# A change to a kernel

A Trainium2 kernel in raw Bass. Each change is traced through the code before it is run; then its result is given, and at the end why.

## The inputs

From the reference program:

~~~python
D_MODEL = 1024
BATCH = 1
SEQ = 256
DEPTH = 2
N_MIXERS = 2
N_CONV = (DEPTH + 1) // 2
N_NSA = DEPTH // 2
CONV_WIDTH = 31
HEAD_DIM = 64
N_HEADS = D_MODEL // HEAD_DIM
N_KV = 4
GROUP = N_HEADS // N_KV
CMP_BLOCK = 32
CMP_STRIDE = 16
CMP_HIDDEN = 256
SLC_BLOCK = 64
N_SEL = 16
WINDOW = 512
Q_BLOCK = 32
ROPE_THETA = 10000.0
NSA_IN = N_HEADS * HEAD_DIM + 6 * N_KV * HEAD_DIM + 3 * N_HEADS
N_GROUPS = 4
EXPERTS_PER_GROUP = 8
N_EXPERTS = N_GROUPS * EXPERTS_PER_GROUP
EXPERT_TOPK = 2
D_EXPERT = 512
EXPERT_BLOCK = 256
PLE_DIM = 256
EPS = 1e-6
NEG = -1e30
kernel_name = "hybrid_conv_nsa_hmoe_ple"
_drawn_inputs = setup_inputs
def setup_inputs(seed: int = 0) -> dict:
    key = jax.random.key(seed)
    ks = iter(jax.random.split(key, 40))
    D, F = D_MODEL, D_EXPERT
    def nrm(shape, fan_in):
        return jax.random.normal(next(ks), shape, jnp.float32) * (fan_in ** -0.5)
    def gain(shape):
        return 1.0 + 0.02 * jax.random.normal(next(ks), shape, jnp.float32)
    def small(shape, s=0.02):
        return s * jax.random.normal(next(ks), shape, jnp.float32)
    x = jax.random.normal(next(ks), (BATCH, SEQ, D), jnp.float32)
    p = jax.random.normal(next(ks), (DEPTH, BATCH, SEQ, PLE_DIM), jnp.float32)
    offset = jax.random.randint(next(ks), (BATCH, 1), 0, 1024, dtype=jnp.int32)
    positions = (offset + jnp.arange(SEQ, dtype=jnp.int32)[None, :]).astype(jnp.int32)
    return {
        "x": x, "p": p, "positions": positions,
        "g_mix": gain((DEPTH, D)), "g_ffn": gain((DEPTH, D)), "g_ple": gain((DEPTH, D)),
        "conv_w_pw1": nrm((N_CONV, D, 2 * D), D), "conv_b_pw1": small((N_CONV, 2 * D)),
        "conv_w_dw": nrm((N_CONV, CONV_WIDTH, D), CONV_WIDTH), "conv_b_dw": small((N_CONV, D)),
        "conv_ln_g": gain((N_CONV, D)), "conv_ln_b": small((N_CONV, D)),
        "conv_w_pw2": nrm((N_CONV, D, D), D), "conv_b_pw2": small((N_CONV, D)),
        "nsa_w_in": nrm((N_NSA, D, NSA_IN), D),
        "nsa_q_norm": gain((N_NSA, HEAD_DIM)), "nsa_k_norm": gain((N_NSA, 3, HEAD_DIM)),
        "nsa_cmp_pe": small((N_NSA, 2, CMP_BLOCK, HEAD_DIM), 0.1),
        "nsa_cmp_w1": nrm((N_NSA, 2, CMP_BLOCK * HEAD_DIM, CMP_HIDDEN), CMP_BLOCK * HEAD_DIM),
        "nsa_cmp_w2": nrm((N_NSA, 2, CMP_HIDDEN, HEAD_DIM), CMP_HIDDEN),
        "nsa_w_out": nrm((N_NSA, N_HEADS * HEAD_DIM, D), N_HEADS * HEAD_DIM),
        "moe_w_rg": nrm((DEPTH, D, N_GROUPS), D), "moe_b_rg": small((DEPTH, N_GROUPS), 0.01),
        "moe_w_re": nrm((DEPTH, D, N_EXPERTS), D), "moe_b_re": small((DEPTH, N_EXPERTS), 0.01),
        "moe_w_gate": nrm((DEPTH, N_EXPERTS, D, F), D), "moe_w_up": nrm((DEPTH, N_EXPERTS, D, F), D),
        "moe_w_down": nrm((DEPTH, N_EXPERTS, F, D), F),
        "ple_w_proj": nrm((DEPTH, PLE_DIM, D), PLE_DIM), "ple_w_gate": nrm((DEPTH, D, D), D),
    }
def setup_inputs(seed=0):
    import zlib
    import numpy as np
    out = dict(_drawn_inputs(seed))
    spreads = {}
    factors = {'g_ple': 8.0, 'nsa_q_norm': 8.0, 'nsa_k_norm': 8.0, 'moe_b_rg': 2.769, 'moe_b_re': 4.107}
    for name, (base, spread) in spreads.items():
        noise = np.random.default_rng([zlib.crc32(name.encode()), seed]).standard_normal(out[name].shape)
        drawn = base * np.exp(spread * noise) if base else spread * noise
        out[name] = __import__('jax').numpy.asarray(drawn.astype(out[name].dtype))
    for name, factor in factors.items():
        out[name] = (out[name] * factor).astype(out[name].dtype)
    return out
~~~

## The kernel

This version passes the check below. Parts that the changes do not touch are left out, as marked.

~~~python
from contextlib import ExitStack
import numpy as np
import concourse.bass as bass
from concourse import mybir
ALU = mybir.AluOpType
ACT = mybir.ActivationFunctionType
F32 = mybir.dt.float32
I32 = mybir.dt.int32
AX = mybir.AxisListType
P = 128
DEPTH = 2
D = 1024
T = 256
NT = T // P
KD = D // P
TAPS = 31
HEADS, DH, NKV = 16, 64, 4
CMP_STRIDE, CMP_BLOCK, CMP_HID = 16, 32, 256
NC_ = T // CMP_STRIDE - 1
# ... lines 20 to 23 left out
EPS = 1e-6
# ... lines 25 to 32 left out
SCALE = DH ** -0.5
# ... lines 34 to 39 left out
def build(nc, x, p, positions, g_mix, g_ffn, g_ple, conv_w_pw1, conv_b_pw1, conv_w_dw, conv_b_dw,
# ... lines 41 to 43 left out
    with ExitStack() as ctx:
        def sb(name, shape, dt=F32):
            return ctx.enter_context(nc.sbuf_tensor(name, shape, dt))
        def sem(name):
            return ctx.enter_context(nc.semaphore(name))
        PS = ctx.enter_context(nc.psum_tensor("PS", [P, 8, 512], F32))
# ... lines 50 to 54 left out
        ppw = sb("ppw", [P, 4096])
# ... lines 56 to 72 left out
        def carve(n):
            a = off[0]
            off[0] += n
            assert off[0] <= 4480, off[0]
            return A[:, a:a + n]
# ... lines 78 to 101 left out
        rt_mem, rt_off = A[:, xfree[0]:xfree[1]], [0]
        def rt(n):
            rt_off[0] += n
            assert rt_off[0] <= xfree[1] - xfree[0]
            return rt_mem[:, rt_off[0] - n:rt_off[0]]
        R = rt(72).rearrange("p (t e) -> p t e", t=2)
        dg = rt(8).rearrange("p (t e) -> p t e", t=2)
        eg = rt(8).rearrange("p (t e) -> p t e", t=2)
        cg = rt(8).rearrange("p (t e) -> p t e", t=2)
        og = rt(8).rearrange("p (t e) -> p t e", t=2)
        lm = rt(64).rearrange("p (t e) -> p t e", t=2)
        dd = rt(64).rearrange("p (t e) -> p t e", t=2)
        O1 = rt(64).rearrange("p (t e) -> p t e", t=2)
        O2 = rt(64).rearrange("p (t e) -> p t e", t=2)
        Cc = rt(64).rearrange("p (t e) -> p t e", t=2)
        cnt = rt(32)
        ext = rt(32)
        sm = rt(32).rearrange("p (n t) -> p n t", t=2)
        off[0] = 0
        sq = ppw[:, 0:1536]
        wgate3 = ppw[:, 1536:1920].rearrange("p (k c) -> p k c", k=KD)
        rot_tmp = ppw[:, 2048:3072]
        tcos = ppw[:, 3072:3840].rearrange("p (t f m e) -> p t f m e", t=2, f=2, m=3)
        gn = ppw[:, 3840:4096].rearrange("p (m e) -> p m e", m=4)
# ... lines 126 to 132 stand in the diff
        mx = carve(2 * 8).rearrange("p (b n) -> p b n", b=2)
        nmx = carve(2 * 8).rearrange("p (b n) -> p b n", b=2)
        sme = carve(2 * 8).rearrange("p (b n) -> p b n", b=2)
        fac = carve(2 * 8).rearrange("p (b n) -> p b n", b=2)
        cst = carve(32 * 3).rearrange("p (n m) -> p n m", n=3)
        mka = carve(2 * NC_).rearrange("p (t n) -> p t n", t=2)
# ... lines 139 to 145 stand in the diff
        h1T = carve(2 * 128).rearrange("p (c n) -> p c n", c=2)
        kcx = carve(64 * 4).rearrange("p (n e) -> p n e", n=4)
        tcc = carve(128 + 64 * 3)
        mcol = carve(8)
        off[0] = 0
        sgm = [carve(256) for _ in range(2)]
        mu = carve(256)
        var = carve(256)
        wdw = carve(8 * TAPS).rearrange("p (c w) -> p c w", c=8)
        accb = [carve(256) for _ in range(2)]
        prow = carve(384)
        dgb = carve(2 * PE_TAPS * P).rearrange("p (b i q) -> p b i q", b=2, i=PE_TAPS)
        pac = [ppw[:, 2304:2560], ppw[:, 2560:2816]]
        ptm = ppw[:, 2816:3072]
        bpw2 = carve(1024)[0:1, :]
        wdw_rows = ppw[0:TAPS, 3072:4096]
        posi = sb("posi", [P, 4], I32)
        pp = ppw[:, 0:2048].rearrange("p (t d) -> p t d", t=NT)
        wproj = ppw[:, 2048:4096].rearrange("p (c d) -> p c d", c=2)
        pin = ppw[:, 0:512].rearrange("p (t d) -> p t d", t=NT)
        pT2 = eqr
        def w_gu(s):
            return ring[:, s, 0:8192].rearrange("p (g k f) -> p g k f", g=2, k=8)
        def w_dn(s):
# ... lines 170 to 179 left out
        S = ring[:, 1, :]
# ... lines 181 to 188 left out
        Pc = S[:, 2048:3072].rearrange("p (t n e) -> p t n e", t=2, n=16)
# ... lines 190 to 192 left out
        qT = hn[:, :, :].rearrange("p t (k q) -> p (t k) q", q=T)
        kT = xnT[:, :, :].rearrange("p (s g) q -> p s g q", s=2)
        x_in, vec_in, misc_in, p_in = sem("x_in"), sem("vec_in"), sem("misc_in"), sem("p_in")
        pw1_in = [sem(f"pw1_in{i}") for i in range(4)]
        w2_in = [sem(f"w2_in{i}") for i in range(2)]
        ple_in = [sem(f"ple_in{i}") for i in range(2)]
        proj_in = sem("proj_in")
        att_in, gate_in, mask_ok, c_bld = sem("att_in"), sem("gate_in"), sem("mask_ok"), sem("c_bld")
        tap_mm, dg_ok, ptap_ok, root_in, root_ok = sem("tap_mm"), sem("dg_ok"), sem("ptap_ok"), sem("root_in"), sem("root_ok")
        x_bld = sem("x_bld")
        pe_step, pool_step = sem("pe_step"), sem("pool_step")
        in_in = [sem(f"in_in{i}") for i in range(5)]
        gu_in = [sem(f"gu_in{i}") for i in range(2)]
        dn_in = [sem(f"dn_in{i}") for i in range(2)]
        out_st = sem("out_st")
        c_pool, c_dve, c_act = sem("c_pool"), sem("c_dve"), sem("c_act")
        const_ok = sem("const_ok")
        vtr, vec_ok = sem("vtr"), sem("vec_ok")
        h_dve, h_act = sem("h_dve"), sem("h_act")
        ssq_ok, var_ok, rs_ok, hn_dve, hn_act, tr_ok = sem("ssq_ok"), sem("var_ok"), sem("rs_ok"), sem("hn_dve"), sem("hn_act"), sem("tr_ok")
        xt_dve, xt_act = sem("xt_dve"), sem("xt_act")
        pw1_mm, sig_ok, glu_ok, conv_ok, lnmm, ln_c, ln_sq, ln_r, silu_ok, out_mm = [
            sem(s) for s in ("pw1_mm", "sig_ok", "glu_ok", "conv_ok", "lnmm", "ln_c", "ln_sq",
                             "ln_r", "silu_ok", "out_mm")]
        ptr, pT_ok, pp_mm, pp_ok = sem("ptr"), sem("pT_ok"), sem("pp_mm"), sem("pp_ok")
        rt_mm, rt_d, rt_e, rt_c, rt_pf, rt_s, rt_row, row_dve, row_act, tab_ok = [
            sem(s) for s in ("rt_mm", "rt_d", "rt_e", "rt_c", "rt_pf", "rt_s", "rt_row", "row_dve",
                             "row_act", "tab_ok")]
        sel_ok, wT_ok, wT_free = sem("sel_ok"), sem("wT_ok"), sem("wT_free")
        ga_mm, xg_ok, xt_mm, xgT_ok = sem("ga_mm"), sem("xg_ok"), sem("xt_mm"), sem("xgT_ok")
        gu_mm, sil_ok, h_ok, ht_mm, hT_ok, y_mm, y_ok = [
            sem(s) for s in ("gu_mm", "sil_ok", "h_ok", "ht_mm", "hT_ok", "y_mm", "y_ok")]
        slot_free = sem("slot_free")
        XN = ("x_sel", "x_ga", "x_xg", "x_xt", "x_xgT", "x_gu", "x_sil", "x_h", "x_ht", "x_hT", "x_y", "x_ysb", "x_done", "x_wT")
        X = {n: sem(n) for n in XN}
        pl_mm, pl_sig, pl_mul = sem("pl_mm"), sem("pl_sig"), sem("pl_mul")
        xp_mm, xp_ok, xpt_mm, xpt_ok, B_ok = sem("xp_mm"), sem("xp_ok"), sem("xpt_mm"), sem("xpt_ok"), sem("B_ok")
        kv_mm, kv_dve, kv_act, gate_mm, gate_ok, q_mm = (sem("kv_mm"), sem("kv_dve"), sem("kv_act"), sem("gate_mm"),
                                                         sem("gate_ok"), sem("q_mm"))
        trig_ok, sin_ok = sem("trig_ok"), sem("sin_ok")
        sq_ok, sq_used, rot_ok = sem("sq_ok"), sem("sq_used"), sem("rot_ok")
        s_sclv = sem("s_sclv")
# ... lines 235 to 241 stand in the diff
            sem(s) for s in ("s_mm", "s_max", "s_exp", "s_fac", "s_scl", "t_mm", "pt_dve", "pt_act", "o_mm",
                             "o_ok")]
        block = ctx.enter_context(nc.Block())
        @block.sync
        def _(sp):
            def cols(w, n):
                return w.rearrange("(k p) n -> p k n", p=P)[:, :, 512 * n:512 * (n + 1)]
            def expert(L, e, s):
                for g, w in enumerate((moe_w_gate, moe_w_up)):
                    sp.dma_start(ring[:, s, 4096 * g:4096 * (g + 1)].rearrange("p (j r) -> p j r", j=4),
                                 w[L, e].rearrange("(j p c) f -> p j (c f)", j=4, c=2)).then_inc(gu_in[s], 16)
                sp.dma_start(ring[:, s, 8192:12288].rearrange("p (f r) -> p f r", f=2),
                             moe_w_down[L, e].rearrange("(f p c) d -> p f (c d)", f=2, c=2)).then_inc(dn_in[s], 16)
            def experts(L):
                with sp.Fori(1, NE // 2) as it:
                    for s in range(2):
                        sp.wait_ge(slot_free, it * 2 + (s - 1 + NE * L))
                        expert(L, it * 2 + s, s)
            def embeddings(L):
                sp.dma_start(pin, p[L, 0].rearrange("(t q) d -> q t d", q=P)).then_inc(p_in, 16)
                sp.dma_start(wproj, ple_w_proj[L].rearrange("(c p) d -> p c d", p=P)).then_inc(proj_in, 16)
            for t in range(NT):
                sp.dma_start(h[:, t, :], x[0, t * P:(t + 1) * P, :]).then_inc(x_in, 16)
            for r, v in ((ROW_MIX, g_mix), (ROW_FFN, g_ffn), (ROW_PLE, g_ple), (ROW_BPW1, conv_b_pw1),
# ... lines 266 to 294 left out
            for m, v in enumerate((nsa_q_norm[0:1, :], nsa_k_norm[0, 1:2, :], nsa_k_norm[0, 2:3, :], nsa_k_norm[0, 0:1, :])):
                sp.dma_start(gn[:, m, :], v.broadcast_to([P, DH])).then_inc(att_in, 16)
            sp.dma_start(invb, inv_freq.broadcast_to([P, DH // 2])).then_inc(att_in, 16)
# ... lines 298 to 327 left out
        def _(pe):
# ... lines 329 to 445 left out
            def moe(L):
# ... lines 447 to 502 left out
                with pe.Fori(0, NE // 2) as it:
                    for s in range(2):
# ... lines 505 to 525 left out
                        with pe.If(more > 0):
                            with pe.Fori(0, more) as r:
                                c = before + r + 1
                                pe.wait_ge(X["x_sel"], c)
                                pe.wait_ge(xgT_ok, gi)
                                gather(xsel).then_inc(X["x_ga"], 1)
                                pe.wait_ge(X["x_xg"], c)
                                xg_T().then_inc(X["x_xt"], 1)
                                pe.wait_ge(X["x_xgT"], c)
                                gate_up(s, xxgT).then_inc(X["x_gu"], 1)
                                pe.wait_ge(X["x_h"], c)
                                h_T().then_inc(X["x_ht"], 1)
                                pe.wait_ge(X["x_hT"], c)
                                down(s).then_inc(X["x_y"], 1)
                                pe.wait_ge(X["x_wT"], c)
                                pe.wait_ge(X["x_ysb"], c)
                                scatter(xwT).then_inc(X["x_done"], 1)
# ... lines 543 to 549 left out
            pe.sem_inc(X["x_done"], 1)
# ... lines 551 to 564 left out
            pe.wait_ge(gate_in, 16)
            for t in range(NT):
                for k in range(KD):
                    i = pe.matmul(PS[:, 6, 64 * t:64 * t + 48], xnT[:, k, t * P:(t + 1) * P], wgate3[:, k, :],
                                  start=(k == 0), stop=(k == KD - 1))
            i.then_inc(gate_mm, 1)
            pe.wait_ge(xp_ok, 2)
            for s in range(2):
                for g in range(NKV):
                    i = pe.transpose(PS[:, s, g * P:(g + 1) * P], xp[:, s, g, :, :].rearrange("p u e -> p (u e)"), ident[:, :])
                i.then_inc(xpt_mm, 1)
            for s in range(2):
                i = pe.transpose(PS[:, 7, 16 * s:16 * s + 16], pei[0:16, s, :], ident[0:16, 0:16])
            i.then_inc(xpt_mm, 1)
            pe.wait_ge(kv_dve, 4)
            pe.wait_ge(kv_act, 4)
            for t in range(NT):
                for n in range(2):
                    pe.wait_ge(in_in[n], 16)
                    tokens_out(dense(R0[2] if n == 0 else WB[0]), 2 + 2 * n + t, t, q_mm)
            for s in range(2):
                pe.wait_ge(w2_in[s], 32)
                pe.wait_ge(B_ok, s + 1)
                w1 = (WB[1] if s == 0 else WB[2]).rearrange("p (j n) -> p j n", j=16)
# ... lines 589 to 595 stand in the diff
                for c in range(2):
                    i = pe.transpose(PS[:, 0, 256 + 64 * c:256 + 64 * c + 60], h1v[s][0:60, c * P:(c + 1) * P], ident[0:60, 0:60])
                i.then_inc(c1_t, 1)
                pe.wait_ge(c1_T, s + 1)
                if s == 0:
                    for c in range(2):
                        i = pe.matmul(PS[0:60, 0, 0:64], h1T[:, c, 0:60], w2c[:, 0, c, :], start=(c == 0), stop=(c == 1))
                else:
                    for c in range(2):
                        for g in range(4):
                            for q in range(4):
# ... lines 607 to 625 stand in the diff
                        hp = 2 * b + kk
# ... lines 627 to 646 stand in the diff
                    pe.wait_ge(s_max, 9 * hp - 1)
                else:
                    pe.wait_ge(sc_d, 1)
                for t in range(NT):
                    for i_ in range(2):
                        r = slice(64 * i_, 64 * i_ + 64)
                        i = pe.matmul(PS[:, 2 * t + i_, 0:256 * (t + 1)], qT[r, hp, t * P:(t + 1) * P],
                                      kT[r, :, g, 0:P * (t + 1)], start=True, stop=True)
                i.then_inc(s_mm, 1)
            def probs_T(hp):
                pe.wait_ge(s_scl, 2 * (hp + 1))
                pe.wait_ge(s_sclv, hp + 1)
                if hp > 0:
                    pe.wait_ge(pt_dve, hp)
                    pe.wait_ge(pt_act, 2 * hp)
                for n in range(12):
                    i_, s, q = n // 6, (n // 3) % 2, n % 3
                    src = Pb[:, hp % 2, i_, 128 * s:128 * s + 128] if q == 0 else \
                        Pb[:, hp % 2, i_, 256 + 256 * s + 128 * (q - 1):256 + 256 * s + 128 * q]
                    i = pe.transpose(PS[:, 4 + n // 4, (n % 4) * P:(n % 4 + 1) * P], src, ident[:, :])
                    if n % 4 == 3:
                        i.then_inc(t_mm, 1)
            def pv(hp):
                g = hp // 2
# ... lines 671 to 681 left out
                for i_ in range(2):
                    hd = 2 * hp + i_
                    r = slice(32 * (hd % 4), 32 * (hd % 4) + NC_)
# ... lines 685 to 689 left out
            for t in range(NT):
                for c in range(4):
                    i = pe.transpose(PS[:, 4 + c // 2, (2 * (c % 2) + t) * P:(2 * (c % 2) + t + 1) * P], Pc[:, t, 4 * c:4 * c + 4, :], ident[:, :])
# ... lines 693 to 706 left out
        def _(pool):
            g = nc.gpsimd
            own = [0]
            def link(i):
                own[0] += 1
                i.then_inc(c_pool, 1)
                pool.wait_ge(c_pool, own[0])
# ... lines 714 to 728 left out
            def rsqrt(n, x):
                pool.wait_ge(var_ok, n)
                g.tensor_tensor(x, x, nhalf[0:x.shape[0], 0:1].broadcast_to(list(x.shape)), ALU.pow).then_inc(rs_ok, 1)
# ... lines 732 to 746 left out
            def moe(L):
# ... lines 748 to 754 left out
                with pool.Fori(0, NE // 2) as it:
                    for s in range(2):
# ... lines 757 to 767 left out
                        with pool.If(more > 0):
# ... lines 769 to 771 left out
                            with pool.Fori(0, more) as r:
                                c = before + r
                                pool.wait_ge(X["x_done"], c + 1)
# ... lines 775 to 779 left out
                                build_block(xcur32, xcurc, xsel, xwT, x_bld, c * 5 + 2, X["x_sel"], X["x_wT"])
# ... lines 781 to 803 left out
            link(g.memset(mka, 0.0))
            link(g.memset(mk1, 1.0))
            for t in range(NT):
                for m, f in ((mka, NEG), (mk1, 0.0)):
                    link(g.affine_select(out=m[:, t, :], in_=m[:, t, :], compare_op=ALU.is_ge, fill=f,
                                         base=t * P - (CMP_BLOCK - 1), pattern=[[-CMP_STRIDE, NC_]], channel_multiplier=1))
            g.memset(mcol[:, 2:3], 0.0).then_inc(mask_ok, 1)
            rsqrt(5, mcol[0:60, 1:2])
# ... lines 812 to 820 left out
        def _(act):
            own = [0]
            def link(i):
                own[0] += 1
                i.then_inc(c_act, 1)
                act.wait_ge(c_act, own[0])
            def norm(a, row):
# ... lines 828 to 835 left out
                act.wait_ge(rs_ok, (1, 2, 3, 4, 6, 7)[a])
# ... lines 837 to 853 left out
            for g in range(NKV):
                fill2(posi[NC_ * g:NC_ * (g + 1), 2:3],
# ... lines 856 to 878 left out
            def moe(L):
# ... lines 880 to 882 left out
                nc.scalar.copy(pT2, PS[:, 5, :].rearrange("p (c q) -> p c q", c=2)).then_inc(pT_ok, 1)
                act.wait_ge(rt_d, 2 * L + 1)
                nc.scalar.activation(eg, dg, ACT.Exp).then_inc(rt_e, 1)
                for n in range(2):
                    for t in range(NT):
                        act.wait_ge(pp_mm, 4 * L + 2 * n + t + 1)
                        nc.scalar.copy(pp[:, t, 512 * n:512 * (n + 1)], PS[:, 2 * n + t, :]).then_inc(pp_ok, 1)
# ... lines 890 to 892 left out
                nc.scalar.copy(wrow, PS[:, 7, :].rearrange("p (a q) -> p a q", a=2)).then_inc(row_act, 1)
                g0 = (NE + 1) * L
                act.wait_ge(ga_mm, g0 + 1)
                nc.scalar.copy(xg, PS[:, BGX, 0:Q4]).then_inc(xg_ok, 1)
                act.wait_ge(tab_ok, L + 1)
                with act.Fori(0, NE // 2) as it:
                    for s in range(2):
# ... lines 900 to 904 left out
                        nc.scalar.copy(xg, PS[:, BGX, 0:Q4]).then_inc(xg_ok, 1)
                        act.wait_ge(y_mm, n)
                        nc.scalar.copy(ysb, PS[:, BY, 0:Q4]).then_inc(y_ok, 1)
# ... lines 908 to 910 left out
                        with act.If(more > 0):
                            with act.Fori(0, more) as r:
                                c = before + r + 1
                                act.wait_ge(X["x_ga"], c)
                                nc.scalar.copy(xg, PS[:, BGX, 0:Q4]).then_inc(X["x_xg"], 1)
                                act.wait_ge(X["x_gu"], c)
                                nc.scalar.activation(gs[64:128, :], PS[0:64, BGU, 0:256], ACT.Silu).then_inc(X["x_sil"], 1)
                                act.wait_ge(X["x_y"], c)
                                nc.scalar.copy(ysb, PS[:, BY, 0:Q4]).then_inc(X["x_ysb"], 1)
                act.wait_ge(slot_free, NE * (L + 1))
                for j in (1, 3):
                    nc.scalar.copy(h[:, :, Q4 * j:Q4 * (j + 1)],
# ... lines 923 to 934 left out
            moe(0)
            norm(3, ROW_MIX + 8)
            for u in range(2):
                act.wait_ge(xp_mm, u + 1)
                nc.scalar.copy(xp[:, :, :, u, :], PS[:, u, :].rearrange("p (s g e) -> p s g e", s=2, g=4)).then_inc(xp_ok, 1)
            for s in range(2):
                for t in range(NT):
                    act.wait_ge(kv_dve, 2 * s + t + 1)
                    nc.scalar.copy(vv[:, t, s, :], PS[:, 2 + 2 * s + t, 256:512]).then_inc(kv_act, 1)
            act.wait_ge(gate_mm, 1)
            nc.scalar.activation(gt, PS[:, 6, 0:128].rearrange("p (t c) -> p t c", t=2)[:, :, 0:48], ACT.Sigmoid).then_inc(gate_ok, 1)
            def squares_and_root(i, t, lo, n):
                if i:
                    act.wait_ge(sq_used, i)
                nc.scalar.activation(sq[:, 0:64 * n].rearrange("p (m e) -> p m e", m=n), raw[:, t, lo:lo + n, :], ACT.Square).then_inc(sq_ok, 1)
                act.wait_ge(root_in, i + 2)
                nc.scalar.activation(ssn[:, 24:24 + n], ssn[:, 24:24 + n], ACT.Sqrt).then_inc(root_ok, 1)
            for t in range(NT):
                squares_and_root(t, t, 16, 8)
            for t in range(NT):
                for n in range(2):
                    act.wait_ge(q_mm, 2 * t + n + 1)
                    nc.scalar.copy(raw[:, t, 8 * n:8 * n + 8, :],
                                   PS[:, 2 + 2 * n + t, :].rearrange("p (m e) -> p m e", m=8)).then_inc(c_act, 1)
# ... lines 959 to 981 stand in the diff
                act.wait_ge(s_max, 8 * (hp + 1) + (hp + 1))
                if hp >= 2:
                    act.wait_ge(s_fac, hp - 1)
                for i_ in range(2):
                    for t in range(NT):
                        for s in range(2):
                            n = 4 * i_ + 2 * t + s
                            v = Pb[:, hp % 2, i_, 256 * t + 128 * (t + 1) * s:256 * t + 128 * (t + 1) * (s + 1)]
                            nc.scalar.activation(v, v, ACT.Exp, scale=SCALE, bias=nmx[:, hp % 2, n:n + 1],
                                                 accum_out=sme[:, hp % 2, n:n + 1]).then_inc(s_exp, 1)
            exps(0)
            for c in range(1):
# ... lines 994 to 1006 stand in the diff
        @block.vector
        def _(dve):
            v = nc.vector
            own = [0]
            def link(i):
                own[0] += 1
                i.then_inc(c_dve, 1)
                dve.wait_ge(c_dve, own[0])
            def bc(ap, dims):
                return ap.broadcast_to(dims)
            def norm(a, row):
                if a > 0 and H_ACT[a]:
                    dve.wait_ge(h_act, H_ACT[a])
                if a > 0:
                    dve.wait_ge(h_dve, H_DVE[a])
                link(v.tensor_tensor_reduce(xnT[:, :, :].rearrange("p k q -> p (k q)")[:, 0:D], h[:, 0, :], h[:, 0, :], 1.0, 0.0,
                                            ALU.mult, ALU.add, rstd[:, 0, 0:1]))
                dve.wait_ge(ssq_ok, a + 1)
                v.tensor_scalar(rstd[:, 1, :], rstd[:, 0, :], 1.0 / D, EPS, ALU.mult, ALU.add).then_inc(var_ok, 1)
                dve.wait_ge(rs_ok, (1, 2, 3, 4, 6, 7)[a])
                v.tensor_scalar(hn[:, 0, :], h[:, 0, :], rstd[:, 1, 0:1], None, ALU.mult).then_inc(hn_dve, 1)
                if a == 0:
                    first_columns()
# ... lines 1030 to 1078 left out
            v.tensor_scalar(var, PS[:, 7, 0:T], 1.0 / D, EPS, ALU.mult, ALU.add).then_inc(root_in, 1)
# ... lines 1080 to 1089 left out
            def first_of(vals, mx_, onehot, idx, n, d):
                link(v.tensor_reduce(mx_, vals, AX.X, ALU.max))
                link(v.tensor_tensor(d, vals, bc(mx_.unsqueeze(2), [P, 2, n]), ALU.subtract))
                link(v.tensor_scalar(onehot, d, 0.0, -BIGI, ALU.is_equal, ALU.mult))
                link(v.tensor_tensor(onehot, onehot, bc(iot[:, 0:n].unsqueeze(1), [P, 2, n]), ALU.add))
                link(v.tensor_reduce(idx, onehot, AX.X, ALU.min))
                link(v.tensor_tensor(onehot, onehot, bc(idx.unsqueeze(2), [P, 2, n]), ALU.is_equal))
            def xgT_copy(dst, L):
                gain = g8[:, :, 4 * L:4 * L + 4].rearrange("p c j -> p j c").unsqueeze(3)
                return v.tensor_tensor(dst.rearrange("p (j c) s -> p j c s", c=2),
                                       PS[:, BGX, Q4:Q4 + 256].rearrange("p (c j s) -> p j c s", c=2, j=4),
                                       bc(gain, [P, 4, 2, SLOTS]), ALU.mult)
# ... lines 1102 to 1105 left out
            def moe(L):
# ... lines 1107 to 1111 left out
                link(v.tensor_reduce(sm[:, 0, :], lg, AX.X, ALU.max))
                v.tensor_tensor(dg, lg, bc(sm[:, 0, :].unsqueeze(2), [P, 2, NG]), ALU.subtract).then_inc(rt_d, 1)
                dve.wait_ge(rt_d, 2 * L + 1)
                link(v.tensor_scalar(og, dg, 0.0, -BIGI, ALU.is_equal, ALU.mult))
                link(v.tensor_tensor(og, og, bc(iot[:, 0:NG].unsqueeze(1), [P, 2, NG]), ALU.add))
                link(v.tensor_reduce(sm[:, 1, :], og, AX.X, ALU.min))
                link(v.tensor_tensor(og, og, bc(sm[:, 1, :].unsqueeze(2), [P, 2, NG]), ALU.is_equal))
                link(v.tensor_scalar(cg, og, -1.0, -NEG, ALU.add, ALU.mult))
                for t in range(NT):
                    grp = [P, NG, NEG_E]
                    link(v.tensor_tensor(lm[:, t, :].rearrange("p (g e) -> p g e", g=NG), le[:, t, :].rearrange("p (g e) -> p g e", g=NG),
                                         bc(og[:, t, :].unsqueeze(2), grp), ALU.mult))
                    link(v.tensor_tensor(lm[:, t, :].rearrange("p (g e) -> p g e", g=NG), lm[:, t, :].rearrange("p (g e) -> p g e", g=NG),
                                         bc(cg[:, t, :].unsqueeze(2), grp), ALU.add))
# ... lines 1126 to 1131 left out
                link(v.tensor_reduce(sm[:, 8, :], eg, AX.X, ALU.add))
# ... lines 1133 to 1139 left out
                for s, (O, ix) in enumerate(((O1, 5), (O2, 7))):
                    link(v.tensor_tensor(dd, pf, O, ALU.mult))
                    link(v.tensor_reduce(sm[:, 10, :], dd, AX.X, ALU.add))
# ... lines 1143 to 1168 left out
                with dve.Fori(0, NE // 2) as it:
                    for s in range(2):
# ... lines 1171 to 1181 left out
                        with dve.If(more > 0):
                            with dve.Fori(0, more) as r:
                                c = before + r + 1
                                dve.wait_ge(X["x_xt"], c)
                                xgT_copy(xxgT, L).then_inc(X["x_xgT"], 1)
                                dve.wait_ge(X["x_sil"], c)
                                hmul().then_inc(X["x_h"], 1)
                                dve.wait_ge(X["x_ht"], c)
                                hT_copy().then_inc(X["x_hT"], 1)
# ... lines 1191 to 1214 left out
            def trig_args():
# ... lines 1216 to 1220 left out
                for rows, dst, k, pos in ((P, trig[:, 0], trk[:, 0], posf[:, 0:1]), (P, trig[:, 1], trk[:, 1], posf[:, 1:2]),
                                          (60, tc2, kc2, posf[0:60, 2:3])):
                    v.tensor_scalar(dst, bc(invb[0:rows, :].unsqueeze(1), [rows, 2, DH // 2]), pos, None, ALU.mult).then_inc(c_dve, 1)
# ... lines 1224 to 1233 left out
            def gain_tables(dst, tr, gains, n):
                def g(lo):
                    x = gains[:, lo:lo + 32]
                    return bc(x.unsqueeze(1), [P, n, 32]) if n else x
# ... lines 1238 to 1251 left out
            ktab = tcc[0:60, 64:192].rearrange("p (f e) -> p f e", f=2)
# ... lines 1253 to 1259 left out
            for s in range(2):
                v.tensor_copy(xpT[:, s, :, :], PS[:, s, :].rearrange("p (g m) -> p g m", g=4)).then_inc(xpt_ok, 1)
                dve.wait_ge(xpt_ok, s + 1)
                for b in range(2):
                    x3 = xpT[:, s, :, 8 * b:8 * b + 8 * NC_].rearrange("p g (n j) -> p j g n", j=8)
                    i = v.tensor_tensor(Bc[:, s, 8 * b:8 * b + 8, :, :], x3,
                                        bc(peT[:, s, 8 * b:8 * b + 8].unsqueeze(2).unsqueeze(3), [P, 8, NKV, NC_]), ALU.add)
                i.then_inc(B_ok, 1)
            for i_, (t, lo, n) in enumerate(((0, 16, 8), (1, 16, 8), (0, 0, 16), (1, 0, 16))):
                dve.wait_ge(sq_ok, i_ + 1)
                v.tensor_reduce(ssn[:, 0:n], sq[:, 0:64 * n].rearrange("p (m e) -> p m e", m=n), AX.X, ALU.add).then_inc(sq_used, 1)
                dve.wait_ge(sq_used, i_ + 1)
                v.tensor_scalar(ssn[:, 24:24 + n], ssn[:, 0:n], 1.0 / DH, EPS, ALU.mult, ALU.add).then_inc(root_in, 1)
                dve.wait_ge(root_ok, i_ + 2)
                link(v.reciprocal(ssn[:, 24:24 + n], ssn[:, 24:24 + n]))
                x_ = raw[:, t, lo:lo + n, :]
                link(v.tensor_tensor(x_, x_, bc(ssn[:, 24:24 + n].unsqueeze(2), [P, n, 64]), ALU.mult))
                for m, lo2, nn in (((0, 0, 16),) if lo == 0 else ((1, 16, 4), (2, 20, 4))):
                    x_ = raw[:, t, lo2:lo2 + nn, :]
                    tA = bc(tcos[:, t, 0, m, :].unsqueeze(1), [P, nn, 64])
                    dst = rotq[:, t, :, :] if m == 0 else rotk[:, t, 4 * (m - 1):4 * m, 0, :]
                    tmp = rot_tmp[:, 0:64 * nn].rearrange("p (m e) -> p m e", m=nn)
                    v.tensor_tensor(dst, x_, tA, ALU.mult).then_inc(c_dve, 1)
                    for f in range(2):
                        i = v.tensor_tensor(tmp[:, :, 32 * f:32 * f + 32], x_[:, :, 32 * (1 - f):32 * (1 - f) + 32],
                                            bc(tcos[:, t, 1, m, 32 * f:32 * f + 32].unsqueeze(1), [P, nn, 32]), ALU.mult)
                        i.then_inc(c_dve, 1)
                    own[0] += 3
                    dve.wait_ge(c_dve, own[0])
                    if m > 0:
                        link(v.tensor_tensor(rotk[:, t, 4 * (m - 1):4 * m, 1, :], dst, tmp, ALU.add))
                    link(v.tensor_tensor(dst, dst, tmp, ALU.add))
                if lo == 0:
                    v.memset(mcol[:, 3 + t:4 + t], 0.0).then_inc(rot_ok, 1)
                elif t == 1:
                    v.memset(mcol[:, 5:6], 0.0).then_inc(rot_ok, 1)
            for s in range(2):
                dve.wait_ge(c1_mm, s + 1)
                xx, t1, sg = sq[0:60, 0:256], sq[0:60, 256:512], sq[0:60, 512:768]
                link(v.tensor_copy(xx, PS[0:60, s, 0:256]))
                link(v.tensor_tensor(t1, xx, xx, ALU.mult))
                link(v.tensor_scalar(t1, t1, 0.044715, 1.0, ALU.mult, ALU.add))
# ... lines 1302 to 1340 stand in the diff
            link(v.tensor_reduce(cst[:, 0, :], pc3, AX.X, ALU.max))
            v.tensor_tensor(pc3, pc3, bc(cst[:, 0, :].unsqueeze(2), [P, 32, NC_]), ALU.subtract).then_inc(sc_d, 1)
            def maxes(hp):
                dve.wait_ge(s_mm, hp + 1)
                if hp >= 2:
                    dve.wait_ge(t_mm, 3 * (hp - 1))
                for i_ in range(2):
                    for t in range(NT):
                        for s in range(2):
                            n = 4 * i_ + 2 * t + s
                            w = 128 * (t + 1)
                            mk = cmask[:, 1, :] if t == 0 else cmask[:, :, :].rearrange("p a b -> p (a b)")
                            v.tensor_tensor_reduce(Pb[:, hp % 2, i_, 256 * t + w * s:256 * t + w * (s + 1)],
                                                   PS[:, 2 * t + i_, w * s:w * (s + 1)], mk, 1.0, NEG, ALU.add, ALU.max,
                                                   mx[:, hp % 2, n:n + 1]).then_inc(s_max, 1)
                dve.wait_ge(s_max, 9 * hp + 8)
                v.tensor_scalar(nmx[:, hp % 2, :], mx[:, hp % 2, :], -SCALE, None, ALU.mult).then_inc(s_max, 1)
            def factors(hp):
                dve.wait_ge(s_exp, 8 * (hp + 1))
                if hp == 0:
                    dve.wait_ge(gate_ok, 1)
                link(v.reciprocal(sme[:, hp % 2, :], sme[:, hp % 2, :]))
                for i_ in range(2):
                    hd = 2 * hp + i_
# ... lines 1365 to 1378 left out
            link(v.tensor_reduce(cst[:, 1, :], pc3, AX.X, ALU.add))
            link(v.reciprocal(cst[:, 2, :], cst[:, 1, :]))
            dve.wait_ge(gate_ok, 1)
            link(v.tensor_tensor(cst[:, 2, :].rearrange("p (t n) -> p t n", t=2), cst[:, 2, :].rearrange("p (t n) -> p t n", t=2),
                                 gt.rearrange("p t (n b) -> p t n b", b=3)[:, :, :, 0], ALU.mult))
            link(v.tensor_tensor(pc3, pc3, bc(cst[:, 2, :].unsqueeze(2), [P, 32, NC_]), ALU.mult))
            v.tensor_tensor(Pc[:, :, :, 0:NC_], Pc[:, :, :, 0:NC_], bc(mk1.unsqueeze(2), [P, 2, 16, NC_]), ALU.mult).then_inc(sc_p, 1)
# ... lines 1386 to 1407 left out
def kernel(**inputs):
# ... lines 1409 to 1415 left out
    half = DH // 2
# ... lines 1417 to 1423 left out
~~~

## The check

Each version is built for the chip and then run in the instruction-level simulator with its race detector on. The run must end, and the outputs must be finite and agree with the reference within bounds. A version can fail by a data race, a semaphore race, a deadlock, NaN or inf, wrong values, a read of memory that it has not written, or a refusal by the build. The simulator fills memory that was never written with NaN and refuses most reads of bytes that still belong to an earlier tile.

## Change 1, to the kernel above

~~~diff
--- before.py
+++ after.py
@@ -126,7 +126,7 @@
         invb = carve(DH // 2)
         trig = carve(128).rearrange("p (t f e) -> p t f e", t=2, f=2)
         trk = carve(128).rearrange("p (t f e) -> p t f e", t=2, f=2)
-        trg = carve(128).rearrange("p (t f e) -> p t f e", t=2, f=2)
+        kcB = carve(128).rearrange("p (g u n) -> p g u n", g=NKV, u=2)
         posf = carve(4)
         gt = carve(96).rearrange("p (t c) -> p t c", t=2)
         ssn = carve(48)
@@ -139,7 +139,6 @@
         mk1 = carve(2 * NC_).rearrange("p (t n) -> p t n", t=2)
         pei = carve(256).rearrange("p (s c) -> p s c", s=2)
         peT = carve(32).rearrange("p (s j) -> p s j", s=2)
-        kcT = carve(60)
         h1v = [sq[:, 768:1024], sq[:, 1024:1280]]
         vcr = carve(256).rearrange("p (g e) -> p g e", g=4)
         w2c = carve(256).rearrange("p (s c e) -> p s c e", s=2, c=2)
@@ -235,7 +234,7 @@
         c1_mm, c1_x, c1_s, c1_g, c1_t, c1_T, kc_mm, kc_x, kct_mm, kcT_ok, vcr_ok = [
             sem(s) for s in ("c1_mm", "c1_x", "c1_s", "c1_g", "c1_t", "c1_T", "kc_mm", "kc_x", "kct_mm",
                              "kcT_ok", "vcr_ok")]
-        qt_mm, qt_dve, qt_act = sem("qt_mm"), sem("qt_dve"), sem("qt_act")
+        qt_mm, qt_act = sem("qt_mm"), sem("qt_act")
         sc_mm, sc_d, sc_e, sc_p, sct_mm, pct_ok = (sem("sc_mm"), sem("sc_d"), sem("sc_e"), sem("sc_p"),
                                                    sem("sct_mm"), sem("pct_ok"))
         s_mm, s_max, s_exp, s_fac, s_scl, t_mm, pt_dve, pt_act, o_mm, o_ok = [
@@ -589,7 +588,7 @@
                 for j in range(16):
                     i = pe.matmul(PS[0:60, s, 0:256], Bc[:, s, j, :, :].rearrange("p g n -> p (g n)"), w1[:, j, :], start=(j == 0), stop=(j == 15))
                 i.then_inc(c1_mm, 1)
-            for s in range(2):
+            def mlp_out(s):
                 pe.wait_ge(c1_g, s + 1)
                 if s == 1:
                     pe.wait_ge(kc_x, 1)
@@ -607,19 +606,17 @@
                                 i = pe.matmul(PS[32 * q:32 * q + NC_, 1, 256 + 64 * g:256 + 64 * g + 64], h1T[:, c, NC_ * g:NC_ * (g + 1)],
                                               w2c[:, 1, c, :], start=(c == 0 and g == 0), stop=(c == 1), skip_group_check=True)
                 i.then_inc(kc_mm, 1)
-            for b in range(4):
-                if b == 0:
-                    pe.wait_ge(rot_ok, 1)
-                    pe.wait_ge(gate_ok, 1)
-                if b == 2:
-                    pe.wait_ge(qt_dve, 1)
-                    pe.wait_ge(qt_act, 1)
+            def k_T(b):
                 for kk in range(2):
                     for t in range(NT):
                         m = 4 * (b // 2) + 2 * (b % 2) + kk
                         i = pe.transpose(PS[:, 6 + b % 2, (2 * kk + t) * P:(2 * kk + t + 1) * P], rotk[:, t, m, :, :], ident[:, :])
                 i.then_inc(qt_mm, 1)
+            mlp_out(0)
             pe.wait_ge(rot_ok, 3)
+            pe.wait_ge(gate_ok, 1)
+            k_T(0)
+            k_T(1)
             for b in range(4):
                 for kk in range(2):
                     for t in range(NT):
@@ -627,20 +624,20 @@
                         i = pe.transpose(PS[:, 2 + b, (2 * kk + t) * P:(2 * kk + t + 1) * P],
                                          rotq[:, t, 2 * hp:2 * hp + 2, :], ident[:, :])
                 i.then_inc(qt_mm, 1)
+            pe.wait_ge(qt_act, 2)
+            k_T(2)
+            k_T(3)
+            mlp_out(1)
             pe.wait_ge(kc_x, 2)
             pe.transpose(PS[:, 0, 384:444], kcx[0:60, 2:4, :], ident[0:60, 0:60]).then_inc(kct_mm, 1)
-            pe.wait_ge(kcT_ok, 1)
+            pe.wait_ge(kcT_ok, 2)
+            pe.wait_ge(qt_act, 8)
+            for hp in range(8):
+                for t in range(NT):
+                    i = pe.matmul(PS[:, 0, 256 * t + 32 * hp:256 * t + 32 * hp + 32], qT[:, hp, t * P:(t + 1) * P],
+                                  kcB[:, hp // 2, :, :].rearrange("p u n -> p (u n)"), start=True, stop=True)
+            i.then_inc(sc_mm, 1)
             pe.wait_ge(vcr_ok, 1)
-            pe.wait_ge(qt_dve, 4)
-            pe.wait_ge(qt_act, 4)
-            for hp in range(8):
-                for t in range(NT):
-                    for i_ in range(2):
-                        r = slice(64 * i_, 64 * i_ + 64)
-                        o = 128 * t + 16 * hp
-                        i = pe.matmul(PS[:, i_, o:o + NC_], qT[r, hp, t * P:(t + 1) * P], kcT[r, NC_ * (hp // 2):NC_ * (hp // 2 + 1)],
-                                      start=True, stop=True)
-            i.then_inc(sc_mm, 1)
             def scores(hp):
                 g = hp // 2
                 if hp > 0:
@@ -959,23 +956,32 @@
                     own[0] += 1
                 act.wait_ge(c_act, own[0])
                 squares_and_root(2 + t, t, 0, 16)
-            for s in range(2):
+            def gelu_sigmoid(s):
                 act.wait_ge(c1_x, s + 1)
                 nc.scalar.activation(sq[0:60, 512:768], sq[0:60, 256:512], ACT.Sigmoid, scale=2.0 * float(np.sqrt(2.0 / np.pi))).then_inc(c1_s, 1)
+            def h1T_copy(s):
                 act.wait_ge(c1_t, s + 1)
                 nc.scalar.copy(h1T[:, :, 0:60], PS[:, 0, 256:384].rearrange("p (c n) -> p c n", c=2)[:, :, 0:60]).then_inc(c1_T, 1)
+            def kT_copy(b, n):
+                act.wait_ge(qt_mm, n)
+                nc.scalar.copy(kT[:, b // 2, 2 * (b % 2):2 * (b % 2) + 2, :],
+                               PS[:, 6 + b % 2, :].rearrange("p (k q) -> p k q", k=2)).then_inc(qt_act, 1)
+            gelu_sigmoid(0)
+            h1T_copy(0)
+            gelu_sigmoid(1)
+            kT_copy(0, 1)
+            kT_copy(1, 2)
+            for b in range(4):
+                act.wait_ge(qt_mm, 3 + b)
+                nc.scalar.copy(qT[:, 2 * b:2 * b + 2, :], PS[:, 2 + b, :].rearrange("p (k q) -> p k q", k=2)).then_inc(qt_act, 1)
+            kT_copy(2, 7)
+            kT_copy(3, 8)
+            h1T_copy(1)
             act.wait_ge(kc_mm, 2)
             act.wait_ge(const_ok, 1)
             for q in range(4):
                 i = nc.scalar.copy(vcr[32 * q:32 * q + NC_, :, :], PS[32 * q:32 * q + NC_, 1, 256:512].rearrange("p (g e) -> p g e", g=4))
             i.then_inc(vcr_ok, 1)
-            for b in (1, 3):
-                act.wait_ge(qt_mm, b + 1)
-                nc.scalar.copy(kT[:, b // 2, 2 * (b % 2):2 * (b % 2) + 2, :],
-                               PS[:, 7, :].rearrange("p (k q) -> p k q", k=2)).then_inc(qt_act, 1)
-            for b in (1, 3):
-                act.wait_ge(qt_mm, 4 + b + 1)
-                nc.scalar.copy(qT[:, 2 * b:2 * b + 2, :], PS[:, 2 + b, :].rearrange("p (k q) -> p k q", k=2)).then_inc(qt_act, 1)
             act.wait_ge(sc_d, 2)
             nc.scalar.activation(Pc[:, :, :, 0:NC_], Pc[:, :, :, 0:NC_], ACT.Exp, scale=SCALE).then_inc(sc_e, 1)
             def exps(hp):
@@ -994,13 +1000,13 @@
                 act.wait_ge(sct_mm, 1)
                 nc.scalar.copy(PcT[:, 0:2, :], PS[:, 4, :].rearrange("p (k q) -> p k q", k=2)).then_inc(pct_ok, 1)
             for hp in range(8):
-                if hp < 7:
-                    exps(hp + 1)
                 if hp >= 2:
                     act.wait_ge(o_mm, hp - 1)
                 for b in (1, 2):
                     act.wait_ge(t_mm, 3 * hp + b + 1)
                     nc.scalar.copy(pT[:, hp % 2, 512 * b:512 * (b + 1)], PS[:, 4 + b, :]).then_inc(pt_act, 1)
+                if hp < 7:
+                    exps(hp + 1)
                 act.wait_ge(o_mm, hp + 1)
                 nc.scalar.copy(OT[:, hp, :], PS[:, 7, 0:256]).then_inc(o_ok, 1)
             moe(1)
@@ -1302,39 +1308,32 @@
                 v.tensor_tensor(t1, t1, xx, ALU.mult).then_inc(c1_x, 1)
                 dve.wait_ge(c1_s, s + 1)
                 v.tensor_tensor(h1v[s][0:60, :], xx, sg, ALU.mult).then_inc(c1_g, 1)
-                if s == 0:
-                    dve.wait_ge(kc_mm, 1)
-                    link(v.tensor_copy(kcx[0:60, 0, :], PS[0:60, 0, 0:64]))
-                    v.tensor_copy(kcx[0:60, 1, :], kcx[0:60, 0, :]).then_inc(kc_x, 1)
-                    dve.wait_ge(kc_x, 1)
-                    link(v.tensor_tensor(kcx[0:60, 1, :], kcx[0:60, 0, :], kcx[0:60, 0, :], ALU.mult))
-                    link(v.tensor_reduce(mcol[0:60, 0:1], kcx[0:60, 1, :], AX.X, ALU.add))
-                    v.tensor_scalar(mcol[0:60, 1:2], mcol[0:60, 0:1], 1.0 / DH, EPS, ALU.mult, ALU.add).then_inc(var_ok, 1)
-                    dve.wait_ge(rs_ok, 5)
-                    link(v.tensor_scalar(kcx[0:60, 0, :], kcx[0:60, 0, :], mcol[0:60, 1:2], None, ALU.mult))
-                    link(v.tensor_tensor(kcx[0:60, 2, :], kcx[0:60, 0, :], ktab[:, 0, :], ALU.mult))
-                    for f in range(2):
-                        link(v.tensor_tensor(kcx[0:60, 1, 32 * f:32 * f + 32], kcx[0:60, 0, 32 * (1 - f):32 * (1 - f) + 32],
-                                             ktab[:, 1, 32 * f:32 * f + 32], ALU.mult))
-                    link(v.tensor_tensor(kcx[0:60, 3, :], kcx[0:60, 2, :], kcx[0:60, 1, :], ALU.add))
-                    v.tensor_tensor(kcx[0:60, 2, :], kcx[0:60, 2, :], kcx[0:60, 1, :], ALU.add).then_inc(kc_x, 1)
-                    dve.wait_ge(kc_x, 2)
-            for b in (0, 2):
-                dve.wait_ge(qt_mm, b + 1)
-                v.tensor_copy(kT[:, b // 2, 2 * (b % 2):2 * (b % 2) + 2, :],
-                              PS[:, 6, :].rearrange("p (k q) -> p k q", k=2)).then_inc(qt_dve, 1)
-            for b in (0, 2):
-                dve.wait_ge(qt_mm, 4 + b + 1)
-                v.tensor_copy(qT[:, 2 * b:2 * b + 2, :], PS[:, 2 + b, :].rearrange("p (k q) -> p k q", k=2)).then_inc(qt_dve, 1)
+            dve.wait_ge(kc_mm, 1)
+            link(v.tensor_copy(kcx[0:60, 0, :], PS[0:60, 0, 0:64]))
+            v.tensor_copy(kcx[0:60, 1, :], kcx[0:60, 0, :]).then_inc(kc_x, 1)
+            dve.wait_ge(kc_x, 1)
+            link(v.tensor_tensor(kcx[0:60, 1, :], kcx[0:60, 0, :], kcx[0:60, 0, :], ALU.mult))
+            link(v.tensor_reduce(mcol[0:60, 0:1], kcx[0:60, 1, :], AX.X, ALU.add))
+            v.tensor_scalar(mcol[0:60, 1:2], mcol[0:60, 0:1], 1.0 / DH, EPS, ALU.mult, ALU.add).then_inc(var_ok, 1)
+            dve.wait_ge(rs_ok, 5)
+            link(v.tensor_scalar(kcx[0:60, 0, :], kcx[0:60, 0, :], mcol[0:60, 1:2], None, ALU.mult))
+            link(v.tensor_tensor(kcx[0:60, 2, :], kcx[0:60, 0, :], ktab[:, 0, :], ALU.mult))
+            for f in range(2):
+                link(v.tensor_tensor(kcx[0:60, 1, 32 * f:32 * f + 32], kcx[0:60, 0, 32 * (1 - f):32 * (1 - f) + 32],
+                                     ktab[:, 1, 32 * f:32 * f + 32], ALU.mult))
+            link(v.tensor_tensor(kcx[0:60, 3, :], kcx[0:60, 2, :], kcx[0:60, 1, :], ALU.add))
+            v.tensor_tensor(kcx[0:60, 2, :], kcx[0:60, 2, :], kcx[0:60, 1, :], ALU.add).then_inc(kc_x, 1)
+            dve.wait_ge(kc_x, 2)
+            link(v.memset(kcB, 0.0))
             dve.wait_ge(kct_mm, 1)
-            v.tensor_copy(kcT, PS[:, 0, 384:444]).then_inc(kcT_ok, 1)
+            for u in range(2):
+                r = slice(64 * u, 64 * u + 64)
+                v.tensor_copy(kcB[r, :, u, 0:NC_], PS[r, 0, 384:444].rearrange("p (g n) -> p g n", g=NKV)).then_inc(kcT_ok, 1)
+            link(v.memset(Pc[:, :, :, NC_:], 0.0))
+            dve.wait_ge(mask_ok, 1)
             dve.wait_ge(sc_mm, 1)
-            dve.wait_ge(mask_ok, 1)
-            link(v.memset(Pc[:, :, :, NC_:], 0.0))
-            for i_ in range(2):
-                for t in range(NT):
-                    i = v.tensor_tensor(Pc[:, t, i_::2, 0:NC_], PS[:, i_, 128 * t:128 * (t + 1)].rearrange("p (m n) -> p m n", m=8)[:, :, 0:NC_],
-                                        bc(mka[:, t, :].unsqueeze(1), [P, 8, NC_]), ALU.add)
+            i = v.tensor_tensor(Pc[:, :, :, 0:NC_], PS[:, 0, :].rearrange("p (t m n) -> p t m n", t=NT, m=HEADS)[:, :, :, 0:NC_],
+                                bc(mka.unsqueeze(2), [P, NT, HEADS, NC_]), ALU.add)
             i.then_inc(sc_d, 1)
             dve.wait_ge(sc_d, 1)
             pc3 = Pc.rearrange("p t n e -> p (t n) e")[:, :, 0:NC_]
~~~

### Trace

1. Hunks in order.
- `trg` (128 columns of A) becomes `kcB`, [P,4,2,16].
- `kcT = carve(60)` goes, so `vcr`, `w2c`, `h1T`, `kcx`, `tcc` and `mcol` move down 60 columns.
- Semaphore `qt_dve` goes.
- PE: the second-stage MLP loop becomes `mlp_out(s)` and the key transposes become `k_T(b)`. The new order is mlp 0, k 0, k 1, four q groups, k 2, k 3, mlp 1.
- PE: the compressed scores become 16 matmuls of 32 columns, all in bank 0. The `vcr_ok` wait moves after them.
- ACT: takes all eight kT/qT copies, with its order rearranged.
- ACT tail: `exps(hp + 1)` moves behind the two pT copies.
- DVE: the kcx chain leaves the s loop. It adds a `kcB` memset, two copies, an earlier `Pc` memset and one add instead of four.

2. Space and names. `kcB` takes exactly the 128 columns of `trg`, and the total falls by 60. No printed line of the new version uses `trg`, `kcT` or `qt_dve`. Most of lines 1216 to 1251 is left out and cannot be searched. The moved buffers share A with the conv phase, and the DMA that fills `w2c` is left out. A uniform shift inside the same overlay shows no new overlap in print.

3. `qt_mm` by hand. k_T(0) gives 1, k_T(1) gives 2, q groups 0..3 give 3..6, k_T(2) gives 7, k_T(3) gives 8. ACT waits 1, 2, then `3 + b` = 3..6, then 7, 8. Each wait names its own group. `qt_act` counts 1, 2, 3..6, 7, 8. Every increment comes from one engine in queue order.

4. Could k_T(2) overwrite bank 6 before it is copied? Its bank is `6 + b % 2` = 6 and k_T(3) uses 7. PE first executes `pe.wait_ge(qt_act, 2)`, which needs both copies of keys 0 and 1 complete. For first use, bank 6 held the gate output and `pe.wait_ge(gate_ok, 1)` stands before k_T(0). Bank 7 held the pei transposes; `peT` is an input of `Bc`, and PE passed `B_ok` earlier. Banks 2 to 5 held the q projection, which ACT copied to `raw` before the rotation behind `rot_ok` 3. `rot_ok` reaches 1 at (1,16,8), then 2 and 3.

5. Is there a cycle between the four engines? PE finishes both c1 groups first. DVE s=0 raises `c1_x` 1, ACT gives `c1_s` 1, DVE gives `c1_g` 1. PE mlp_out(0) transposes and raises `c1_t` 1, ACT h1T_copy(0) raises `c1_T` 1, and `kc_mm` reaches 1. DVE meanwhile goes to s=1, waiting only `c1_mm` 2. ACT gelu_sigmoid(1) answers `c1_x` 2 after h1T_copy(0), and `c1_g` reaches 2. ACT then serves k 0, k 1, the q groups, k 2 and k 3, none of which PE holds back for DVE beyond `rot_ok`. mlp_out(1) needs `c1_g` 2 and `kc_x` 1, and DVE supplies both. Its `c1_T` 2 comes from h1T_copy(1), behind kT_copy(3, 8), whose transposes precede it on PE. DVE reaches `kc_x` 2 through Pool's `rsqrt(5, ...)`, fed by `var_ok`. Everything advances.

6. Shared scratch in `sq`: `xx`, `t1`, `sg` are the same columns for s=0 and s=1. Formerly `kc_mm` stood between the trips. Now `v.tensor_tensor(h1v[0], xx, sg)` is followed by `dve.wait_ge(c1_mm, 2)` and a copy that overwrites `xx`. This is write-after-read on one engine. The Trainium skill's Vector page has a following operation start only once the pipeline has emptied; its warning about same-engine hazards concerns reads of fresh writes. The later instruction's write therefore follows the earlier read. No fresh value is read across that gap, though this is a new unlinked pair.

7. ACT's gelu_sigmoid(1) overwrites `sg`, which DVE read for h1v[0]. ACT has passed `c1_t` 1, which PE raised after `c1_g` 1, so that read is complete. h1v[0] and h1v[1] are separate columns, 768:1024 and 1024:1280. h1T is rewritten for s=1 after `c1_t` 2, and PE's matmuls on the old h1T precede that transpose.

8. Bank 0 conflicts. mlp_out(0) writes it after `c1_g` 1, so the linked DVE copy out of it has finished. DVE's read of columns 0:64 is linked and ends before `kc_x` 1, and mlp_out(1) waits for that. ACT reads 256:384 before `c1_T`. Bank 1: DVE's s=1 read ends before `c1_g` 2, and PE writes its 256:512 afterwards. The kcx transpose into 384:444 waits for `kc_x` 2. The score matmuls cover the whole bank and wait for `kcT_ok` 2, both copies.

9. Values of `kcB`. The transpose puts kcx row 2 on partitions 0..63 and row 3 on 64..127; both hold the same rotated sum. Copy u=0 fills rows 0..63 at u=0, and u=1 fills 64..127 at u=1. A linked memset zeroes the rest, including n=15. With hp=0, qT rows 0..63 (head 0) meet only u=0, and rows 64..127 (head 1) only u=1. The rhs `kcB[:, hp // 2]` is [128,32]. Outputs: hp=0,t=0 at 0:32; hp=3,t=1 at 352:384; hp=7,t=1 at 480:512. Column 256t+32hp+16u equals 256t+16·head, exactly `p (t m n)` with m=16. The former `i_::2` placed head 2hp+i_ in the same slot of Pc.

10. Operand rules. Copies start at partition 0 or 64 on both sides. The add has one PSUM and one SBUF input with three free dimensions, fp32. `bc(mka.unsqueeze(2), ...)` has shape [P,2,16,15], matching Pc's slice. `mask_ok` is waited first. Each matmul is `start=True, stop=True`; it overwrites its own 32 columns, and cleared bits harm no other group because nothing accumulates.

11. The early `Pc` memset lies in `S[:, 2048:3072]`. Could PE still read rotated rows or weights there? DVE has passed `kct_mm` 1, which follows every projection, k/q transpose and MLP matmul on PE, and matmuls complete in order. Only the compressed scores remain, which read `qT` and `kcB`. The padding memset is linked.

12. Moved `vcr_ok`: compressed scores no longer write bank 1. `scores` writes banks 0..3 and is issued after `pe.wait_ge(vcr_ok, 1)`; bank 0 is guarded by `sc_d` 1. Banks 2 and 3 were emptied under `qt_act` 8, as was 4 for the later Pc transposes.

13. ACT tail. At hp=0 it waits `t_mm` 2 and 3, then exps(1), then `o_mm` 1. probs_T(0) needs the scaling of exps(0), already issued. At hp=3 it waits `o_mm` 2, `t_mm` 11 and 12, then exps(4) with `s_fac` 3. At hp=7 no exps. `s_exp` keeps its order, and the maxes for hp+2 still wait `t_mm` 3(hp+1), which lies behind exps(hp). The main PE and DVE loops are left out, but no printed wait asks for exps(hp+1) before probs_T(hp).

14. Weighing. No printed line fails. The riskiest new access is the block-diagonal `kcB` read over all 128 partitions, closed by `link(v.memset(kcB, 0.0))` and `pe.wait_ge(kcT_ok, 2)`. Residual risks are the unlinked reuse of `xx` in step 6, and unseen users of `trg` or of the moved buffers. The forecast is a pass; a data race is the likeliest alternative.

Verdict before the run: it passes the check (chance of passing: 80 in 100).

### Result

The version failed with a data race.

~~~text
RaceCondition: Single-core race (core 0)
WRITE(ppw) without proper synchronization with prior op READ(ppw) which is DVE instruction #524, but this WRITE is only synchronized with DVE instructions through #523.
Prior Instruction I-4916 : DVE TensorTensor wait:S[c1_s]>=1 out=[dt.float32@ppw_set+768:[[4096, 60], [1, 256]]] in=[dt.float32@ppw_set:[[4096, 60], [1, 256]], dt.float32@ppw_set+512:[[4096, 60], [1, 256]]] op=AluOpType.mult  update:S[c1_g]++1
Current Instruction I-4918 : DVE TensorCopy wait:S[c1_mm]>=2 out=[dt.float32@ppw_set:[[4096, 60], [1, 256]]] in=[dt.float32@PS_set+512:[[4096, 60], [1, 256]]]  update:S[c_dve]++1
~~~

## Why change 1 failed

Another version passed the same check. Against the failing version:

~~~diff
--- before.py
+++ after.py
@@ -1300,6 +1300,8 @@
                 elif t == 1:
                     v.memset(mcol[:, 5:6], 0.0).then_inc(rot_ok, 1)
             for s in range(2):
+                if s == 1:
+                    dve.wait_ge(c1_g, 1)
                 dve.wait_ge(c1_mm, s + 1)
                 xx, t1, sg = sq[0:60, 0:256], sq[0:60, 256:512], sq[0:60, 512:768]
                 link(v.tensor_copy(xx, PS[0:60, s, 0:256]))
~~~

The moved kcx chain took a wait with it. At s = 0 DVE ends with `v.tensor_tensor(h1v[s][0:60, :], xx, sg, ALU.mult).then_inc(c1_g, 1)`, which reads `xx`, columns 0:256 of `sq`. The next DVE instruction is now s = 1's `link(v.tensor_copy(xx, PS[0:60, s, 0:256]))`, which overwrites them. Its only wait is `c1_mm` 2. PE raises that before `mlp_out(0)` waits `c1_g`, so it says nothing about instruction #524. DVE is covered through #523, likely the `c1_x` multiply, via `c1_s` 1.

The same lines stand in the passing kernel. There `if s == 0:` held `dve.wait_ge(kc_mm, 1)`, which follows `c1_g` 1 through `c1_t` and `c1_T`.

The repair's `dve.wait_ge(c1_g, 1)` at s = 1 waits for the reader itself, so it orders the pair and does more than silence the check. The deciding rule behind the message: a write after a read of the same bytes on DVE needs a completion wait or an explicit drain between them.

Chip harm is not run. The Trainium skill's Vector page draws the next operation after the last input is consumed and the pipeline is empty, but adds that one that is not held starts earlier. Its measured failures are reads after writes. Both operations run forward over the same columns, so harm looks unlikely, but the page does not settle it.

The trace in hindsight. Step 6 found the exact pair and closed it wrongly: "The later instruction's write therefore follows the earlier read." It took the Vector page's drain as an ordering that the race detector accepts. It also left out that page's qualification that an operation which is not held starts earlier.

The printed code pointed the other way. The author puts a wait between dependent DVE steps, with `link` or another semaphore such as `kc_x`, and in the old text `dve.wait_ge(kc_mm, 1)` lay between the two trips. Following `c1_mm` back would have shown that PE increments it twice before any wait on `c1_g`. Step 5 states that very order, "PE finishes both c1 groups first", without drawing the consequence.

Step 7 proved the same multiply complete for ACT's write of `sg`, through `c1_t`. That chain reaches ACT, and DVE never waits on it before its own overwrite. Step 14 listed the reuse as a residual risk and still forecast a pass. No second fault was named.

To carry over. When a block is moved out of a loop in raw Bass, list the waits that leave with it, and for each scratch buffer reused by the next trip find a wait that covers the last reader's completion, even when reader and writer are both on DVE.
